# A change to a kernel

A Trainium2 kernel in raw Bass. Each change is traced through the code before it is run; then its result is given, and at the end why.

## The inputs

From the reference program:

~~~python
D_MODEL = 1024
BATCH = 1
SEQ = 512
DEPTH = 1
A_HEADS = 4
A_HEAD_DIM = 128
IDX_HEADS = 8
IDX_DIM = 64
TOPK_MAX = 256
B_HEADS = 4
B_KEY_DIM = 128
B_VAL_DIM = 128
B_CHUNK = 64
C_HEADS = 4
C_Q_RANK = 384
C_KV_RANK = 256
C_NOPE = 128
C_ROPE = 64
C_V = 128
ROPE_THETA = 10000.0
REL_BUCKETS = 32
REL_MAX_DIST = 128
D_FF = -(-8 * D_MODEL // (3 * 256)) * 256
QBLOCK = 128
EPS = 1e-6
N_BRANCH = 3
NEG_BIG = -1e30
LB_FLOOR = 1e-30
A_WIDTH = A_HEADS * A_HEAD_DIM
B_WIDTH = B_HEADS * B_VAL_DIM
C_WIDTH = C_HEADS * C_V
IN_SPLITS = (A_HEADS * A_HEAD_DIM, A_HEAD_DIM, A_HEAD_DIM,
             IDX_HEADS * IDX_DIM, IDX_DIM, IDX_HEADS,
             B_HEADS * B_KEY_DIM, B_HEADS * B_KEY_DIM,
             B_HEADS * B_VAL_DIM, B_HEADS * B_VAL_DIM,
             C_Q_RANK, C_KV_RANK, C_ROPE,
             N_BRANCH * D_MODEL)
IN_COLS = sum(IN_SPLITS)
ATTN_WIDTH = 512
N_HEADS = 8
HEAD_DIM = 64
N_KV_GROUPS = 2
HEADS_PER_GROUP = N_HEADS // N_KV_GROUPS
def setup_inputs(seed=0):
    out = dict(first_inputs(seed))
    for name, value in second_inputs(seed + 1).items():
        if name != "x":
            out[name + "_2"] = value
    return out
def setup_inputs(seed=0):
    import zlib
    import numpy as np
    out = dict(_drawn_inputs(seed))
    spreads = {}
    factors = {'mla_q_norm': 8.0,
     'mla_kv_norm': 8.0,
     'hgrn_out_norm': 8.0,
     'attn_norm': 4.16,
     'ffn_norm': 5.251,
     'final_norm': 2.828,
     'b_ada_2': 8.0,
     'norm_g_2': 8.0,
     'q_norm_g_2': 8.0,
     'k_cmp_norm_g_2': 8.0,
     'k_slc_norm_g_2': 8.0,
     'k_win_norm_g_2': 8.0,
     'cmp_pos_k_2': 8.0,
     'cmp_pos_v_2': 8.0,
     'cmp_w1_k_2': 5.345,
     'cmp_w2_k_2': 5.165,
     'ssm_a_re_2': 64.0,
     'ssm_a_im_2': 64.0,
     'ssm_log_dt_2': 64.0,
     'ssm_b_re_2': 64.0,
     'ssm_b_im_2': 64.0,
     'ssm_c_re_2': 64.0,
     'ssm_c_im_2': 64.0,
     'glu_w_2': 3.237,
     'glu_b_2': 180.244}
    for name, (base, spread) in spreads.items():
        noise = np.random.default_rng([zlib.crc32(name.encode()), seed]).standard_normal(out[name].shape)
        drawn = base * np.exp(spread * noise) if base else spread * noise
        out[name] = __import__('jax').numpy.asarray(drawn.astype(out[name].dtype))
    for name, factor in factors.items():
        out[name] = (out[name] * factor).astype(out[name].dtype)
    return out
~~~

## The kernel

This version passes the check below. Parts that the changes do not touch are left out, as marked.

~~~python
import itertools
import math
import numpy as np
from concourse import mybir
F32 = mybir.dt.float32
I32 = mybir.dt.int32
BF16 = mybir.dt.bfloat16
F32R = mybir.dt.float32r
ALU = mybir.AluOpType
ACT = mybir.ActivationFunctionType
AX = mybir.AxisListType
P = 128
T = 512
NT = T // P
D = 1024
KD = D // P
NEG = -1e30
TAKEN = -3e38
EPS = 1e-6
CHUNK = 2048
SLOTS = 4
# ... lines 22 to 30 left out
STEPS_N = T // STEP
# ... lines 32 to 36 left out
LOG_FLOOR = math.log(1e-30)
# ... lines 38 to 45 left out
def constants():
# ... lines 47 to 65 left out
    tt = np.arange(T).reshape(NT, P).T[:, :, None]
# ... lines 67 to 71 left out
    c["misc"] = np.tile(np.array([-0.5, EPS, math.pi / 2, -LOG_FLOOR], np.float32), (P, 1))
# ... lines 73 to 151 left out
    at = {n: i for i, (n, _) in enumerate(plan())}
# ... lines 153 to 238 left out
    at, out = 0, {}
# ... lines 240 to 246 left out
    def up(self, sem, name=None, by=1):
        n = self.count[sem.name] = self.count.get(sem.name, 0) + by
        if name is not None:
            assert name not in self.named, name
            self.named[name] = n
        return n
    def at(self, name):
        return self.known[name] if self.known is not None else 1
def two_blocks_kernel(nc, wstream, ssm, xT, consts, small, pos_row, pos_col, pos_key, gated, outT, known):
    tally = Tally(known)
    up, at = tally.up, tally.at
# ... lines 258 to 269 left out
    wide = sb("wide", 5760)
    work = sb("work", 4608)
# ... lines 272 to 279 left out
    stat = sb("stat", 512)
# ... lines 281 to 285 left out
    work_r, tiles_r = rounded("work", 4608), rounded("tiles", 22 * T)
    X = x_sb[:, :].rearrange("p (k t) -> p k t", k=KD)
    H = h_sb[:, :].rearrange("p (k t) -> p k t", k=KD)
# ... lines 289 to 292 left out
    def con(name):
        a, b = coff[name]
        return cst[:, a:b]
    def sm(name):
        a, b = soff[name]
        return sml[:, a:b]
    ident, ones, causal = con("ident"), con("ones"), con("causal")
    FIRST = coff["misc"][1]
    score = nc.alloc_psum_tensor("score", [P, 4 * T], F32)
    sums_ = nc.alloc_psum_tensor("sum", [P, 2 * T], F32)
    U = [nc.alloc_psum_tensor(f"turn{i}", [P, T], F32) for i in range(2)]
    S = [score[:, z * T:(z + 1) * T] for z in range(2)]
    G = [sums_[:, T:2 * T], score[:, 2 * T:3 * T], score[:, 3 * T:4 * T]]
    O = [sums_[:, 0:T]]
    PAIR = [score[:, 0:2 * T], score[:, 2 * T:4 * T]]
    OUT = [sums_[:, 0:T], sums_[:, T:2 * T]]
    def part(t, a, n, **shape):
        v = t[:, a:a + n]
        return v.rearrange("p (k t) -> p k t", **shape) if shape else v
# ... lines 312 to 327 left out
    REL = [part(wide, 5376 + 24 * v, 24).bitcast(BF16) for v in range(2)]
    KEYSTEP, KEYSIGN = part(wide, 5120, P), part(wide, 5248, P)
    STEP_OF = ("dve", "act", "pool", "act")
    EIGHTHS = [(key, o) for key in range(NT) for o in range(8)]
    BIAS_BANKS = [[S[0], S[1]], [U[0], U[1]]]
    def STEPS(i, by):
        return part(work, ((2, 4)[by == "pool"] + i % 2) * T, T)
    def SIGNS(n):
        return part(work, (1, 6, 7, 8)[n // 2 % 4] * T + n % 2 * 256, 256).bitcast(BF16)
# ... lines 337 to 342 left out
    LOGITS = [part(work, 4 * T, T), part(work, 5 * T, T)]
# ... lines 344 to 356 left out
    ROOT_FFN = part(work, 5 * T, T)
    HIDDEN_EARLY = 10
    HIDDEN_HEAD = [part(work_r, 8 * T, T), part(wide_r, 10 * T, T)] + [H_HEAD[:, k, :] for k in range(KD)]
    HIDDEN_HEAD += [H_REST[:, k, :] for k in range(KD)] + XG_HEAD[0:4]
    TL_REST = tiles_r[:, :].rearrange("p (k t) -> p k t", k=22)
    SIDE = [3, 5, 6, 3]
    IN_TURNS = [(z, b4) for b4 in range(4) for z in range(2)]
    ADA = part(rows, 0, 3 * D)
    MIX = [0, 1, 2, 3, 4, 18, 19, 20]
    OUT_HEAD = {9 + i: H_REST[:, i, :] for i in range(KD)}
    OUT_HEAD.update({5 + i: part(work_r, (6 + i) * T, T) for i in range(3)})
    OUT_HEAD[8] = part(wide_r, 10 * T, T)
    SQ = [part(wide, (8 + z) * T, T) for z in range(2)] + [part(work, z * T, T) for z in (6, 7, 2, 3)]
    DIAG = [part(work, 4 * T, T), part(work, 5 * T, T)]
    SILU_C, MOD, GAIN2, POSB = stat[:, 192:200], stat[:, 200:224], stat[:, 224:232], stat[:, 232:240]
    R2 = part(wide, 0, NT * 1048, k=NT)
    KT2 = part(rows, 0, 4 * T, k=4)
    HIDK = part(rows, 2048, P, k=2)
    HIDV = part(rows, 2176, 512).rearrange("p (k g n) -> p k g n", k=2, g=2)
    def HROW(kv):
        return part(work, 8 * T + 256 * (kv == "v"), 256)
    CB = {kv: part(heads, 2048 * i, 32 * 2 * NCMP, k=32) for i, kv in enumerate("kv")}
    KC2, KCB, VB = part(rows, 2688, 256, k=2), part(rows, 2944, 128, k=2), TL[:, 0, :]
# ... lines 380 to 391 left out
    ATT = part(work, 0, 4 * T, k=NT)
    def K2(i):
        return part(work, 4 * T + i * T, T, k=NT)
    GB = [part(wide, 4712 + 32 * z, 32, k=NT) for z in range(3)]
    KCRAW = part(work, 4 * T + 4 * T + 2 * 256 - P, P)
    QR = part(work, 0, 4 * T, k=NT)
    GLUB = stat[:, 236:240]
    U_BY_STEP = part(work, 0, 4 * T, k=4)
# ... lines 400 to 403 left out
    B0 = [v.rearrange("p (j c) -> p j c", j=16) for v in (cst[:, coff["reset"][0]:coff["reset"][1]], part(wide, 4200, T))]
    CK = [v.rearrange("p (j a c) -> p j a c", j=16, a=STEP + 1) for v in (part(rows, 0, 2560), part(heads, 0, 2560))]
    TOEP = nc.alloc_sbuf_tensor_at("toep", [P, 16 * P], F32, offset=base["probs"])[:, :].rearrange("p (j c) -> p j c", j=16)
    SSM_D = prow[:, :].bitcast(F32)
    def SSM(name, b=0):
        if name in ("t1", "t2", "wr", "wi"):
            return {"t1": part(rows, 2560, T), "t2": part(heads, 2560, T), "wr": part(heads, 3072, T), "wi": part(heads, 3584, T)}[name]
        return part(work, (("sr", "si", "sin", "cos").index(name) * 2 + b % 2) * T, T)
    def by_tile(v):
# ... lines 413 to 419 stand in the diff
    slot_in = [sem(f"slot{i}_in") for i in range(SLOTS)]
    gemm_full, gemm_done = sem("gemm_full"), sem("gemm_done")
    score_full, score_done = sem("score_full"), sem("score_done")
    turn_full, turn_done = sem("turn_full"), sem("turn_done")
    sum_full, sum_done = sem("sum_full"), sem("sum_done")
    signs_used, steps_used, pool_used = sem("signs_used"), sem("steps_used"), sem("pool_used")
    bias_done = sem("bias_done")
    heads_used, cmp_used = sem("heads_used"), sem("cmp_used")
    spilled, x_back = [sem(f"spilled{z}") for z in range(2)], sem("x_back")
    act_step, dve_step, pool_step = sem("act_step"), sem("dve_step"), sem("pool_step")
    ssm_in, b0_in, u4_in, toep_in, y_in, stored = sem("ssm_in"), sem("b0_in"), sem("u4_in"), sem("toep_in"), sem("y_in"), sem("stored")
    y_full, y_done = sem("y_full"), sem("y_done")
    chunks = [(n, columns_of(parts)) for n, parts in plan()]
    chunk_at = {n: i for i, (n, _) in enumerate(chunks)}
# ... lines 434 to 454 left out
    for i, (n_, k_) in enumerate(BESIDE):
# ... lines 456 to 468 left out
    with block:
        @block.sync
        def _(sp):
            sp.dma_start(sml[:, 0:KD], small[:, 0:KD]).then_inc(gain_in, 16)
            sp.dma_start(x_sb[:, 0:2 * T], xT[:, 0:2 * T]).then_inc(x_in[0], 16)
            for i, (name, cols) in enumerate(chunks):
                if i == 1:
                    for z in range(1, 4):
                        sp.dma_start(x_sb[:, 2 * T * z:2 * T * (z + 1)], xT[:, 2 * T * z:2 * T * (z + 1)]).then_inc(x_in[z], 16)
                    sp.dma_start(cst[:, 0:FIRST], consts[:, 0:FIRST]).then_inc(first_in, 16)
                if i == 2:
                    sp.dma_start(sml[:, KD:], small[:, KD:]).then_inc(small_in, 16)
                if i == 3:
                    sp.dma_start(cst[:, FIRST:], consts[:, FIRST:]).then_inc(const_in, 16)
                    sp.dma_start(prow[:, :], pos_row).then_inc(pos_in, 16)
# ... lines 484 to 490 stand in the diff
                        sp.dma_start(CK[z][:, :, 0, :], ssm[:, (2 + z) * T:(3 + z) * T].rearrange("p (j c) -> p j c", j=16)).then_inc(ssm_in, 16)
                    for z in range(2):
                        sp.dma_start(B0[z], ssm[:, z * T:(z + 1) * T].rearrange("p (j c) -> p j c", j=16)).then_inc(b0_in, 16)
                if name == "cmp_k2":
                    sp.wait_ge(y_done, 4)
                    for r in range(4):
                        for m in range(STEP):
                            sp.dma_start(tiles[32 * r:32 * r + 32, 14 * T:18 * T].rearrange("p (k a m) -> p k a m", k=4, a=STEP)[:, :, m, :],
                                         U4[32 * m:32 * m + 32, r:16:4, :]).then_inc(y_in, 16)
                if i >= SLOTS:
                    last = chunks[i - SLOTS][0]
                    sp.wait_ge(*used(last))
                if name == "rows2_w":
                    sp.wait_ge(gemm_done, at("have u"))
                    for r in range(4):
                        for m in range(STEP):
                            sp.dma_start(U4[32 * m:32 * m + 32, r:16:4, :], U_BY_STEP[32 * r:32 * r + 32, :, m * P:(m + 1) * P]).then_inc(u4_in, 16)
                if name[:3] == "gin":
                    j = int(name[4:])
                    for z in range(2):
                        sp.wait_ge(spilled[z], 16 * (2 * j + 2))
                    sp.dma_start(chunk(name).rearrange("p (b t) -> p b t", b=4),
                                 gated[4 * j:4 * j + 4].rearrange("b p t -> p b t")).then_inc(slot_in[i % SLOTS], 16)
                    continue
                sp.dma_start(ring[:, (i % SLOTS) * CHUNK:(i % SLOTS) * CHUNK + cols],
                             wstream[i, :, 0:cols]).then_inc(slot_in[i % SLOTS], 16)
            sp.wait_ge(dve_step, at("out 3"))
            sp.dma_start(outT[:, 0:4 * T], x_sb[:, 0:4 * T]).then_inc(stored, 16)
            for j in range(4, KD):
                sp.wait_ge(turn_done, at(f"added out {j}"))
                sp.dma_start(outT[:, j * T:(j + 1) * T], x_sb[:, j * T:(j + 1) * T]).then_inc(stored, 16)
            sp.wait_ge(stored, 16 * 5)
        @block.tensor
        def _(pe):
            seen, sums = set(), [0]
# ... lines 526 to 531 left out
            def gemm_bank():
                n = tally.count.get("gemm_full", 0)
                if n >= 3:
                    pe.wait_ge(gemm_done, n - 2)
                return G[n % 3]
# ... lines 537 to 541 left out
            def turn_bank():
                n = tally.count.get("turn_full", 0)
                if n >= 2:
                    pe.wait_ge(turn_done, n - 1)
                return U[n % 2]
            def sum_bank():
                n = sums[0]
                sums[0] += 1
                if n >= 1:
                    pe.wait_ge(sum_done, n)
                return O[0]
# ... lines 553 to 573 left out
            def split_tile(out, name, c, acts, ready=None, halves=False):
                n = len(acts)
                for k, (ah, ar) in enumerate(acts):
# ... lines 577 to 579 left out
                    last = any(c0 + k_ == at_c + P for _, c0, k_ in piece_of[name])
# ... lines 581 to 649 left out
            def spread(name, i=0):
                b = turn_bank()
                pe.wait_ge(dve_step, at(f"diagonal {name}"))
                pe.matmul(b[:, :], ones, DIAG[i], start=True, stop=True).then_inc(turn_full, 1)
                up(turn_full)
# ... lines 655 to 668 left out
            def attention(name, heads, query, key, value, width, masked=None, beside=None):
                items = [(n, h) for n in range(NT) for h in range(heads)]
                last = len(items)
                for i in range(last + 3):
# ... lines 673 to 694 left out
                    if 2 <= i <= last + 1:
# ... lines 696 to 698 left out
                        pe.wait_ge(turn_done, at(f"{name} probsT {i - 2}"))
# ... lines 700 to 703 left out
                        mm.then_inc(sum_full, 1)
# ... lines 705 to 733 left out
            pe.wait_ge(gemm_done, at("tile ik 0"))
# ... lines 735 to 751 left out
            for h in range(4):
                q, k = TL[:, 9 + h, :], TL[:, h, :]
                pe.wait_ge(gemm_done, at("tile bq 3"))
                pe.wait_ge(act_step, at("keys rec"))
# ... lines 756 to 775 left out
                pe.wait_ge(turn_done, at(f"rec weights {h}"))
                pe.wait_ge(gemm_done, at("have bi"))
# ... lines 778 to 780 left out
                mm.then_inc(sum_full, 1)
# ... lines 782 to 787 left out
            pe.wait_ge(turn_done, at("ckvT"))
# ... lines 789 to 810 left out
            pe.wait_ge(turn_done, at("qpeT"))
            pe.wait_ge(gemm_done, at("have vc"))
# ... lines 813 to 818 left out
            pe.wait_ge(turn_done, tally.count["turn_full"])
            pe.wait_ge(score_done, tally.count["score_full"])
            pe.wait_ge(sum_done, sums[0])
            for i, (key, o) in enumerate(EIGHTHS):
                if i == 0:
                    pe.wait_ge(score_done, tally.count["score_full"])
                elif i == 1:
                    pe.wait_ge(turn_done, tally.count["turn_full"])
                else:
                    pe.wait_ge(bias_done, i - 1)
                for g in range(4 * o, 4 * o + 4):
                    by = STEP_OF[g % 4]
                    pe.wait_ge(*{"act": (act_step, at(f"signs {i} {g}") if by == "act" else 0), "dve": (dve_step, at(f"steps {i}")),
# ... lines 832 to 873 left out
            pe.wait_ge(dve_step, at("summed ffn"))
            for n in range(NT):
                mm = pe.matmul(b[:, n:n + 1], XG_SQUARE[0][:, n * P:(n + 1) * P], ones[:, 0:1], start=True, stop=True)
            mm.then_inc(score_full, 1)
            up(score_full, "full sums ffn")
            for j in range(1, NFF):
                b = gemm_bank()
                split_product(b[:, :], f"ff_{j}", 0, acts).then_inc(gemm_full, 1)
                up(gemm_full, f"full ff gate {j}")
                if j == 1:
                    b = sum_bank()
                    pe.wait_ge(dve_step, at("diagonal ffn"))
                    pe.matmul(b[:, :], ones, DIAG[0], start=True, stop=True).then_inc(sum_full, 1)
                    up(sum_full, "full spread ffn")
                b = turn_bank()
# ... lines 889 to 898 left out
            for j in range(8):
                b = turn_bank()
                for z in range(2):
                    for mm in split_down(b[:, :], j, z):
                        pass
                    if z == 0:
                        tally.named[f"used down_{j}_0"] = tally.count["turn_full"] + 1
                mm.then_inc(turn_full, 1)
                up(turn_full)
                tally.named[f"used down_{j}_1"] = tally.count["turn_full"]
            b = turn_bank()
# ... lines 910 to 932 stand in the diff
                b = gemm_bank()
                for jj in range(4):
                    mm = pe.transpose(b[:, jj * P:(jj + 1) * P], BT[z][:, 4 * b4 + jj, :], ident)
                mm.then_inc(gemm_full, 1)
                up(gemm_full)
            def out_weights():
                pe.wait_ge(dve_step, at("ssm matrices"))
                pe.wait_ge(b0_in, 32)
                for b4 in range(4):
                    b = gemm_bank()
# ... lines 943 to 951 left out
            for b4 in range(5):
                if b4 < 4:
                    for z in range(2):
                        b = turn_bank()
                        pe.wait_ge(gemm_done, at(f"in weights {z} {b4}"))
# ... lines 957 to 964 left out
                if b4 >= 1:
                    i = b4 - 1
                    b = O[0]
                    pe.wait_ge(*((y_done, i) if i else (sum_done, sums[0])))
                    pe.wait_ge(toep_in, 16 * (STEP - 1))
                    pe.wait_ge(dve_step, at(f"states {i}"))
                    sr, si = by_tile(SSM("sr", i)), by_tile(SSM("si", i))
# ... lines 972 to 1016 left out
            def hidden_out(kv):
                b = turn_bank()
                pe.wait_ge(turn_done, at(f"hidden T {kv}"))
# ... lines 1020 to 1027 left out
            def compressed_scores():
                pe.wait_ge(turn_done, at("kcT"))
# ... lines 1030 to 1043 left out
            def compressed_sums(n):
                b = turn_bank()
                pe.wait_ge(turn_done, at(f"cmp probsT {n // 2}"))
# ... lines 1047 to 1051 left out
            def pair_scores(p):
                a_, n, h = ITEMS[2 * p]
                cols, j = (n + 1) * P, h // 2
                if p == 0:
                    pe.wait_ge(turn_done, at("qrT 3"))
                elif p == 1:
                    pe.wait_ge(gemm_done, at("hidden v"))
# ... lines 1059 to 1078 left out
            def pair_sums(i):
                a_, n, h = ITEMS[i]
                g, at_v = h // 4, 640 + 256 * a_
                if h % 4 == 0:
                    if i < 8:
                        pe.wait_ge(*((y_done, 4) if i == 0 else (gemm_done, at("hidden v"))))
                    else:
                        pe.wait_ge(sum_done, at(f"pair o {i - 5}"))
                pe.wait_ge(turn_done, at(f"pair probsT {i}"))
# ... lines 1088 to 1090 left out
                mm.then_inc(sum_full, 1)
# ... lines 1092 to 1140 left out
            for j in range(4, 8):
                split_product(turn_bank()[:, :], f"wout2_{j // 2}", j % 2 * KD * P, acts).then_inc(turn_full, 1)
                up(turn_full)
        @block.scalar
        def _(act):
            def step(ins, name=None, sem_=act_step):
                n = up(sem_, name)
                ins.then_inc(sem_, 1)
                act.wait_ge(sem_, n)
            drained = [0]
            def drain(out, name=None, func=ACT.Identity, bias=0.0, scale=1.0, cols=T, rows_=P, src=None):
                n = drained[0]
                drained[0] += 1
# ... lines 1154 to 1156 left out
            def attention_exp(name, heads, logits=None, beside=None):
                for i in range(NT * heads):
# ... lines 1159 to 1163 left out
                    if h == 0 and n >= 2:
                        act.wait_ge(sum_done, at(f"{name} o {n - 2}"))
                    src = S[(at(f"full {name} score {i}") - 1) % 2][:, 0:cols] if logits is None else logits(i, cols)
                    step(act.activation(probs[:, i % 2 * T:i % 2 * T + cols], src, ACT.Exp,
                                        bias=stat[:, 8 + i % 2:9 + i % 2], scale=1.0 if logits is None else -1.0,
# ... lines 1169 to 1187 left out
            def sums_out(name, n=NT):
                step(act.activation(SC["c"][:, 0:1], con("misc")[:, 1:2], ACT.Sqrt))
                k = drained[0]
                drained[0] += 1
# ... lines 1192 to 1224 left out
            act.wait_ge(dve_step, at("rstd attn"))
            for n in range(NT):
                drain(ROW[:, n, 0:200], "have av" if n == NT - 1 else None, scale=ROOT[:, n:n + 1], cols=200)
# ... lines 1228 to 1262 left out
            def drains1():
# ... lines 1264 to 1267 left out
                for i in range(4):
                    k = drained[0]
                    drained[0] += 1
# ... lines 1271 to 1320 left out
            def rec_ends(h):
                act.wait_ge(dve_step, at(f"rec args {h}"))
                step(act.activation(REC_E[1], REC_E[1], ACT.Exp))
                if h:
                    act.wait_ge(dve_step, at(f"rec scaled {h - 1} {LEVELS - 1}"))
                step(act.activation(REC_E[0], TL[:, 5 + h, :], ACT.Exp), f"rec ends {h}")
            def rec_squares(h):
                act.wait_ge(sum_full, at(f"full rec o {h}"))
# ... lines 1329 to 1331 left out
            def latent_normed(i):
                v, n = (CQ, CKV)[i // NT], i % NT
                if i == 0:
                    act.wait_ge(pool_step, at("rstd latents"))
# ... lines 1336 to 1369 left out
            def signs(i):
                key, o = EIGHTHS[i]
                for g in range(4 * o, 4 * o + 4):
                    if STEP_OF[g % 4] == "act":
# ... lines 1374 to 1376 left out
                        step(act.activation(SIGNS(n)[:, 0:T - key * P], prow[:, key * P:].bitcast(F32), ACT.Sign,
                                            bias=KEYSIGN[:, 32 * key + g:32 * key + g + 1]), f"signs {i} {g}")
# ... lines 1379 to 1400 left out
            act.wait_ge(dve_step, at("dsa done"))
# ... lines 1402 to 1411 left out
            for j in range(8):
                if j < 7:
                    weight_heads()
                act.wait_ge(turn_done, at(f"added ffn {j}"))
                step(act.activation(XG_HEAD[j], X[:, j, :], ACT.Identity, scale=sm("g_ffn")[:, j:j + 1]), f"head ffn {j}")
                square(f"ffn {j}", XG_SQUARE[j], X[:, j, :])
            weight_heads()
            step(act.activation(SC["c"][:, 0:1], con("misc")[:, 1:2], ACT.Sqrt))
            act.wait_ge(score_full, at("full sums ffn"))
            b = S[(at("full sums ffn") - 1) % 2]
            step(act.activation(ROOT, b[:, 0:NT], ACT.Sqrt, bias=con("misc")[:, 1:2], scale=1.0 / D), "root ffn")
            step(act.activation(MEAN[:, 0:NT], b[:, 0:NT], ACT.Identity, bias=con("misc")[:, 1:2], scale=1.0 / D), "mean ffn", score_done)
            for j in range(NFF):
                if j >= 2:
                    act.wait_ge(turn_done, at(f"ff {j - 2}"))
                drained[0] += 1
                act.wait_ge(dve_step, at(f"ff scaled {j}"))
                step(act.activation(part(work, j % 2 * T, T), part(work, (2 + j % 2) * T, T), ACT.Tanh, scale=0.5), f"ff gate {j}", gemm_done)
# ... lines 1430 to 1432 left out
                if j == 7:
                    step(act.activation(SC["dt"], sm("log_dt"), ACT.Exp), "dt")
                if j == 10:
                    act.wait_ge(dve_step, at("ssm turn"))
                    step(act.activation(SC["v"], SC["rho"], ACT.Exp, scale=float(STEP)))
                    step(act.activation(SC["rho"], SC["rho"], ACT.Exp), "rho")
                    step(act.activation(SC["s"], SC["t"], ACT.Sin, scale=TWO_PI_IN))
                    step(act.activation(SC["h"], SC["t"], ACT.Sin, scale=TWO_PI_IN / 2))
                    step(act.activation(SC["c"], SC["t"], ACT.Abs))
                    step(act.activation(SC["c"], SC["c"], ACT.Sin, scale=-TWO_PI_IN, bias=con("misc")[:, 2:3]), "ssm trig")
            act.wait_ge(*used(f"ff_{NFF - 1}"))
            for k in range(HIDDEN_EARLY, NFF):
                act.wait_ge(turn_done, at(f"ff {k}"))
                head(f"hidden {k}", HIDDEN_HEAD[k], TL[:, k, :])
            for j in range(8):
                if j < 7:
                    weight_heads(4)
                act.wait_ge(turn_done, at(f"added final {j}"))
                if j >= 3:
                    act.wait_ge(dve_step, at(f"summed final {j - 2}"))
# ... lines 1453 to 1471 stand in the diff
                def project2(tiles_):
                    for n, i in tiles_:
                        dst, src = (U_BY_STEP[:, i, :] if n == "u" else TL[:, dest2[n] + i, :]), None
                        if n in ("u", "zs"):
                            dst = dst.rearrange("p (a m) -> p m a", a=STEP)
                            src = lambda g: g[:, :].rearrange("p (m a) -> p m a", a=STEP)
                        drain(dst, f"have {n}" if i == 3 else f"have {n} {i}", scale=scale2.get(n, 1.0), src=src)
# ... lines 1479 to 1489 left out
            def waves(b):
                act.wait_ge(dve_step, at(f"phases {b}"))
                step(act.activation(SSM("sin", b), SSM("cos", b), ACT.Sin, scale=TWO_PI_IN))
                step(act.activation(SSM("cos", b), SSM("cos", b), ACT.Abs))
                step(act.activation(SSM("cos", b), SSM("cos", b), ACT.Sin, scale=-TWO_PI_IN, bias=con("misc")[:, 2:3]), f"waves {b}")
            def gelu(b):
                act.wait_ge(y_full, b + 1)
# ... lines 1497 to 1502 stand in the diff
            waves(0)
            for b4 in range(4):
                if b4 == 0:
                    for k in range(4):
                        drain(TOEP[0:32, 4 * k:4 * k + 4, :], "out weights" if k == 3 else None,
                              src=lambda g: g[0:32, :].rearrange("p (j c) -> p j c", j=4))
# ... lines 1509 to 1522 left out
            for j in range(4):
                drain(H[:, 4 + j, :], f"glu {j}", func=ACT.Tanh, scale=0.5, bias=GLUB[:, j:j + 1])
# ... lines 1525 to 1534 left out
            for i, (a_, n, h) in enumerate(ITEMS):
# ... lines 1536 to 1539 left out
                if h % 4 == 0 and i >= 16:
                    act.wait_ge(sum_done, at(f"pair o {i - 13}"))
                step(act.activation(PROB(i)[:, 0:cols], PAIR_OF(p)[:, i % 2 * T:i % 2 * T + cols], ACT.Exp,
                                    bias=stat[:, 8 + i % 4:9 + i % 4], scale=1.0,
# ... lines 1544 to 1550 left out
                if i in (42, 44, 46, 48):
                    if i == 42:
                        act.wait_ge(turn_done, at("cmp added 3"))
# ... lines 1554 to 1560 left out
        def _(dve):
            def step(ins, name=None, sem_=dve_step):
                n = up(sem_, name)
                ins.then_inc(sem_, 1)
                dve.wait_ge(sem_, n)
            turned = [0]
            def split(name, x, head, rest):
                dve.wait_ge(act_step, at(f"head {name}"))
                tt(rest, x, head.bitcast(F32), ALU.subtract, f"split {name}")
            rested = [0]
            def weight_rests(n=1, upto=None):
                for p in range(rested[0], rested[0] + n if upto is None else upto):
                    name, c, cols = pieces[p]
                    dve.wait_ge(act_step, at(f"head {p}"))
# ... lines 1575 to 1578 left out
            def rstd(mean, root):
                z = SC["t"][:, 0:NT]
                step(dve.reciprocal(root, root))
                step(dve.tensor_tensor(z, root, root, ALU.mult))
                step(dve.tensor_tensor(z, z, mean, ALU.mult))
                step(dve.tensor_scalar(z, z, -0.5, 1.5, ALU.mult, ALU.add))
                step(dve.tensor_tensor(root, root, z, ALU.mult))
            def diagonal(name, v, i=0):
                step(dve.tensor_tensor(part(DIAG[i], 0, T, k=NT), ident.unsqueeze(1).broadcast_to([P, NT, P]),
                                       v.unsqueeze(2).broadcast_to([P, NT, P]), ALU.mult), f"diagonal {name}")
            def scale_by_spread(name, gain, dst, mark, then=None):
                m = turned[0]
                turned[0] += 1
                dve.wait_ge(turn_full, m + 1)
                for k in range(KD):
                    step(dve.scalar_tensor_tensor(out=dst[:, k, :], in0=X[:, k, :], scalar=gain(k), in1=U[m % 2][:, :],
                                                  op0=ALU.mult, op1=ALU.mult), f"{mark} {name} {k}")
                    if k == KD - 1:
                        step(dve.memset(stat[:, 60:61], 0.0), None, turn_done)
                    if then is not None:
                        then(k)
            def rms_scale(name, gain, heads, before=None):
                dve.wait_ge(act_step, at(f"root {name}"))
                dve.wait_ge(gemm_done, at(f"mean {name}"))
# ... lines 1603 to 1612 left out
            def add_squares(name, k, acc, x, last):
                dve.wait_ge(act_step, at(f"squared {name} {k}"))
                tt(acc, acc, x, ALU.add, last)
            def take_turn(name, dst, scalar=None, cols=T, rows_=P, view=None, eng=None):
                n = turned[0]
                turned[0] += 1
                dve.wait_ge(turn_full, n + 1)
                src = U[n % 2][0:rows_, 0:cols]
                if view is not None:
                    src = view(src)
                if scalar is None:
                    ins = dve.tensor_copy(dst, src)
                else:
                    ins = dve.tensor_scalar(dst, src, scalar, None, ALU.mult)
                step(ins, name, turn_done)
            def attention_max(name, heads, finish, take_o=None, biased=None, beside=None):
                items = [(n, h) for n in range(NT) for h in range(heads)]
                last = len(items)
                for i in range(last + 3):
# ... lines 1632 to 1645 left out
                    if 1 <= i <= last:
                        n, h = items[i - 1]
                        if i - 1 >= 2:
                            dve.wait_ge(sum_full, at(f"{name} summed {i - 3}"))
# ... lines 1650 to 1655 left out
            def small_rstd(name, mean, n):
                step(dve.tensor_scalar(mean, mean, 1.0 / n, EPS, ALU.mult, ALU.add), f"mean {name}")
                dve.wait_ge(pool_step, at(f"rstd {name}"))
            def tt(out, a, b, op, name=None):
                step(dve.tensor_tensor(out, a, b, op), name)
            def ts(out, a, s1, s2, o1, o2=None, name=None):
                step(dve.tensor_scalar(out, a, s1, s2, o1, *([o2] if o2 is not None else [])), name)
            def stt(out, a, s_, b, o1, o2, name=None, sem_=dve_step):
                step(dve.scalar_tensor_tensor(out=out, in0=a, scalar=s_, in1=b, op0=o1, op1=o2), name, sem_)
            def sum_out(fill, write):
                dve.wait_ge(sum_full, at(fill))
                write(O[0])
            def probs_over_sums(name, dst, heads):
                def finish(n):
                    last = (n + 1) * heads - 1
                    dve.wait_ge(score_done, at(f"{name} probs {last}"))
                    r = stat[:, 16 + (n % 2) * 8:16 + (n % 2) * 8 + heads]
                    step(dve.reciprocal(r, r))
                    dve.wait_ge(sum_full, at(f"{name} summed {last}"))
# ... lines 1675 to 1688 left out
            for k in range(KD):
                dve.wait_ge(act_step, at(f"head raw {k}"))
                stt(RAW_REST[:, k, :], X[:, k, :], sm("g_attn")[:, k:k + 1], RAW_HEAD[:, k, :].bitcast(F32), ALU.mult, ALU.subtract, f"split raw {k}")
                if k == 1:
                    weight_rests(2)
                    dve.wait_ge(act_step, at("squared attn 0"))
# ... lines 1695 to 1700 left out
            dve.wait_ge(gemm_done, at("have av"))
# ... lines 1702 to 1731 left out
            for i in range(TOPK // 8):
# ... lines 1733 to 1735 left out
                if i == 7:
                    dve.wait_ge(act_step, at("rec ln"))
# ... lines 1738 to 1741 left out
            dve.wait_ge(act_step, at("rec floor"))
# ... lines 1743 to 1750 left out
            dve.wait_ge(gemm_done, at("tile bq 3"))
            dve.wait_ge(act_step, at("keys rec"))
# ... lines 1753 to 1758 left out
            def rec_cross(h):
                dve.wait_ge(act_step, at(f"rec ends {h}"))
# ... lines 1761 to 1766 left out
            def rec_mean(h):
                r = stat[:, 32 + h:48:4]
                dve.wait_ge(act_step, at(f"squared rec {h}"))
                ts(r, r, EPS, None, ALU.add, name=f"mean rec {h}")
            def rec_normed(h):
                dve.wait_ge(pool_step, at(f"rstd rec {h}"))
# ... lines 1773 to 1778 left out
            for h in range(4):
# ... lines 1780 to 1797 left out
                if h:
                    dve.wait_ge(sum_full, at(f"full rec o {h - 1}"))
# ... lines 1800 to 1803 left out
                for l in range(LEVELS):
# ... lines 1805 to 1807 left out
                    dve.wait_ge(act_step, at(f"rec e {h} {l}"))
# ... lines 1809 to 1816 left out
                    if h == 1 and l < 4:
                        dve.wait_ge(gemm_done, at(f"tanh bg {l}"))
# ... lines 1819 to 1821 left out
                    if (h, l) == (2, 5):
                        dve.wait_ge(act_step, at("squared latents"))
# ... lines 1824 to 1859 left out
            dve.wait_ge(act_step, at("trig"))
# ... lines 1861 to 1869 left out
            dve.wait_ge(gemm_done, at("have qpe"))
# ... lines 1871 to 1928 left out
            dve.wait_ge(act_step, at("tanh c"))
# ... lines 1930 to 1985 left out
            def raw_rest(k):
                dve.wait_ge(act_step, at(f"head ffn {k}"))
                stt(H_REST[:, k, :], X[:, k, :], sm("g_ffn")[:, k:k + 1], XG_HEAD[k].bitcast(F32), ALU.mult, ALU.subtract, f"split ffn {k}")
            def squares_ffn(k):
                if k == 1:
                    raw_rest(0)
                    dve.wait_ge(act_step, at("squared ffn 0"))
# ... lines 1993 to 1995 left out
            dve.wait_ge(act_step, at("root ffn"))
            dve.wait_ge(score_done, at("mean ffn"))
            rstd(MEAN[:, 0:NT], ROOT)
            diagonal("ffn", ROOT)
            dve.wait_ge(sum_full, at("full spread ffn"))
            step(dve.tensor_copy(ROOT_FFN, O[0][:, :]), None, sum_done)
            c = SC
            def ssm_turns():
                dve.wait_ge(act_step, at("dt"))
# ... lines 2005 to 2017 left out
            def ssm_scalars():
                dve.wait_ge(act_step, at("ssm trig"))
# ... lines 2020 to 2037 left out
            for j in range(NFF):
# ... lines 2039 to 2042 left out
                dve.wait_ge(gemm_done, at(f"ff gate {j}"))
# ... lines 2044 to 2052 left out
                if j in ADA_AT:
# ... lines 2054 to 2057 left out
                    for z in range(2):
                        k, done = 2 * (i % 4) + z, (f"used {name}", None)[1 - z]
                        if k == 0:
                            ts(acc, w[:, z, :], SILU_C[:, k:k + 1], None, ALU.mult, name=done)
                        else:
                            stt(acc, w[:, z, :], SILU_C[:, k:k + 1], acc, ALU.mult, ALU.add, done)
                    if i == 11:
                        step(dve.memset(stat[:, 60:61], 0.0), "ada summed")
# ... lines 2066 to 2075 left out
            def cols32(name):
                return SSM(name).rearrange("p (j c) -> p j c", j=16)
            def fold_out_weights():
                t1, t2, c0, c1 = cols32("t1"), cols32("t2"), CK[0][:, :, 0, :], CK[1][:, :, 0, :]
                tt(t1, c1, over(c["ki"]), ALU.mult)
                tt(t2, c0, over(c["ki"]), ALU.mult)
                tt(c0, c0, over(c["kr"]), ALU.mult)
                tt(c0, c0, t1, ALU.subtract)
                tt(c1, c1, over(c["kr"]), ALU.mult)
                stt(c1, c1, -1.0, t2, ALU.mult, ALU.subtract)
            def next_out_weights(k):
                t1, t2 = cols32("t1"), cols32("t2")
                before, after = [[CK[z][:, :, k + e, :] for z in range(2)] for e in range(2)]
                for z, op in ((0, ALU.add), (1, ALU.subtract)):
                    tt(t1, before[z], over(c["x"]), ALU.mult)
                    tt(t2, before[1 - z], over(c["y"]), ALU.mult)
                    tt(after[z], t1, t2, op)
            def next_in_weights(a):
                t1, t2 = cols32("t1"), cols32("t2")
                before, after = [[BK[z][:, :, a - e, :] for z in range(2)] for e in range(2)]
                for z, op in ((0, ALU.subtract), (1, ALU.add)):
                    tt(t1, before[z], over(c["x"]), ALU.mult)
                    tt(t2, before[1 - z], over(c["y"]), ALU.mult)
                    tt(after[z], t1, t2, op)
# ... lines 2100 to 2126 stand in the diff
            tally.named["in matrices"] = tally.count[dve_step.name]
# ... lines 2128 to 2133 stand in the diff
                t1, t2, r = by_tile(SSM("t1")), by_tile(SSM("t2")), by_tile(SSM("cos", b))
                hi, lo = [c[n][:, 4 * b:4 * b + 4].unsqueeze(2).broadcast_to([P, 4, STEPS_N]) for n in ("hi", "lo")]
                m = con("time").unsqueeze(1).broadcast_to([P, 4, STEPS_N])
                tt(t1, m, hi, ALU.mult)
                ts(t2, t1, ROUND, ROUND, ALU.add, ALU.subtract)
                tt(t1, t1, t2, ALU.subtract)
                tt(t2, m, lo, ALU.mult)
                tt(t1, t1, t2, ALU.add)
                ts(r, t1, 0.5, -0.5, ALU.min, ALU.max, name=f"phases {b}")
# ... lines 2143 to 2149 stand in the diff
                dve.wait_ge(act_step, at(f"waves {b}"))
                m = turned[0]
                turned[0] += 2
                br, bi_ = U[m % 2][:, :], U[(m + 1) % 2][:, :]
                dve.wait_ge(turn_full, m + 2)
                tt(wr, br, c_, ALU.mult)
                tt(t1, bi_, s_, ALU.mult)
                tt(wr, wr, t1, ALU.add)
                step(dve.tensor_tensor(t1, br, s_, ALU.mult), None, turn_done)
                step(dve.tensor_tensor(wi, bi_, c_, ALU.mult), None, turn_done)
                tt(wi, wi, t1, ALU.subtract)
                for jj in range(4):
                    rho = c["v"][:, 4 * b + jj:4 * b + jj + 1].broadcast_to([P, STEPS_N])
                    for w in (by_tile(wr)[:, jj, :], by_tile(wi)[:, jj, :]):
                        step(dve.tensor_tensor_scan(w, rho, w, 0.0, ALU.mult, ALU.add))
# ... lines 2165 to 2167 left out
                tt(t1, wi, s_, ALU.mult)
                tt(sr, sr, t1, ALU.subtract)
                tt(si, wr, s_, ALU.mult)
                tt(t1, wi, c_, ALU.mult)
                tt(si, si, t1, ALU.add, f"states {b}")
                if b + 2 < 4:
                    phases(b + 2)
            dve.wait_ge(gemm_done, at("have rows2"))
            ts(stat[:, 64:128], sm("g_q"), 0.125, None, ALU.mult)
            NORMED = (("q", 0, 8, stat[:, 64:128], 128), ("ksl", 512, 2, sm("g_ks"), 160), ("kwn", 768, 2, sm("g_kw"), 168))
            for name, c0, heads_, gain, c1 in NORMED:
                sq = part(work, 4 * T, NT * heads_ * 64, k=NT)
                v = R2[:, :, c0:c0 + heads_ * 64]
                tt(sq, v, v, ALU.mult)
                r = stat[:, c1:c1 + NT * heads_]
                step(dve.tensor_reduce(r, sq.rearrange("p n (h d) -> p n h d", h=heads_), AX.X, ALU.add))
                ts(r, r, 1.0 / 64, EPS, ALU.mult, ALU.add, name=f"mean {name}")
            for name, c0, heads_, gain, c1 in NORMED:
                v, r = R2[:, :, c0:c0 + heads_ * 64], stat[:, c1:c1 + NT * heads_]
                dve.wait_ge(pool_step, at(f"rstd {name}"))
# ... lines 2188 to 2213 left out
            dve.wait_ge(gemm_done, at("have vcr 0"))
            blocks("k", 0)
            blocks("v", 1)
            dve.wait_ge(act_step, at("tanh zs"))
# ... lines 2218 to 2232 left out
            for j in range(4):
                dve.wait_ge(gemm_done, at(f"glu {j}"))
# ... lines 2235 to 2242 left out
            dve.wait_ge(act_step, at("branch gates"))
# ... lines 2244 to 2251 left out
            def compressed(p):
# ... lines 2253 to 2268 left out
                if p == 2:
# ... lines 2270 to 2277 left out
                    dve.wait_ge(pool_step, at("rstd kc"))
# ... lines 2279 to 2294 left out
                if p == CMP_AT + 4:
                    dve.wait_ge(act_step, at("cmp exp"))
# ... lines 2297 to 2311 left out
            def pair_finish(i):
# ... lines 2313 to 2318 left out
                dve.wait_ge(sum_full, at(f"pair summed {i}"))
# ... lines 2320 to 2326 left out
            def attention_rest(n):
                cols = slice(n * P, (n + 1) * P)
                dve.wait_ge(act_step, at(f"head attn T {n}"))
# ... lines 2330 to 2339 left out
            for p in range(32 + 2):
# ... lines 2341 to 2352 left out
                if 1 <= p <= 32:
                    for i in (2 * p - 2, 2 * p - 1):
                        if i >= 4:
                            dve.wait_ge(sum_full, at(f"pair summed {i - 4}"))
# ... lines 2357 to 2369 left out
                if p == 7:
                    dve.wait_ge(act_step, at("tanh za"))
# ... lines 2372 to 2381 left out
        def _(pool):
            def step(ins, name=None):
                n = up(pool_step, name)
                ins.then_inc(pool_step, 1)
                pool.wait_ge(pool_step, n)
            pool.wait_ge(const_in, 16)
            half = con("misc")[:, 0:1]
            for name, v in (("rec 0", stat[:, 32:48:4]), ("rec 1", stat[:, 33:48:4]), ("latents", stat[:, 48:56]), ("rec 2", stat[:, 34:48:4]),
# ... lines 2390 to 2401 left out
                pool.wait_ge(dve_step, at(f"mean {name}"))
# ... lines 2403 to 2433 left out
~~~

## The check

Each version is built for the chip and then run in the instruction-level simulator with its race detector on. The run must end, and the outputs must be finite and agree with the reference within bounds. A version can fail by a data race, a semaphore race, a deadlock, NaN or inf, wrong values, a read of memory that it has not written, or a refusal by the build. The simulator fills memory that was never written with NaN and refuses most reads of bytes that still belong to an earlier tile.

## Change 1, to the kernel above

~~~diff
--- before.py
+++ after.py
@@ -413,7 +413,8 @@
         return v.rearrange("p (j m) -> p j m", j=4)
     SC = {n: stat[:, 240 + 16 * i:256 + 16 * i] for i, n in enumerate(
         ("dt", "turn", "hi", "lo", "rho", "t", "u", "s", "c", "h", "x", "y", "den", "kr", "ki", "v"))}
-    MEAN, ROOT, MEAN2, ROOT2 = SC["dt"][:, 0:8], SC["rho"][:, 0:4], SC["u"][:, 0:4], SC["s"][:, 0:4]
+    MEAN, ROOT = SC["dt"][:, 0:8], SC["rho"][:, 0:4]
+    EPS2, RSTD2, RSTD_FINAL = stat[:, 61:62], part(work, 4 * T, T), part(wide, 4816, T)
     def sem(name):
         return nc.alloc_semaphore(name)
     gain_in, first_in, const_in, small_in, pos_in, x_in = sem("gain_in"), sem("first_in"), sem("const_in"), sem("small_in"), sem("pos_in"), [sem(f"x{i}_in") for i in range(4)]
@@ -484,7 +485,6 @@
                     sp.dma_start(pcol[:, :], pos_col).then_inc(pos_in, 16)
                     sp.dma_start(pkey[:, :], pos_key).then_inc(pos_in, 16)
                 if name == "rows2_s":
-                    sp.wait_ge(gemm_full, at("full sums final"))
                     sp.wait_ge(turn_full, at("full ada"))
                     for z in range(2):
                         sp.dma_start(BK[z][:, :, STEP - 1, :], ssm[:, z * T:(z + 1) * T].rearrange("p (j c) -> p j c", j=16)).then_inc(ssm_in, 16)
@@ -910,23 +910,19 @@
             pe.wait_ge(dve_step, at("ada summed"))
             for i in range(24):
                 if i == 16:
-                    sums_b = gemm_bank()
-                    pe.wait_ge(dve_step, at("summed final"))
-                    pe.wait_ge(act_step, at("squared block2 7"))
-                    for z in range(2):
-                        for n in range(NT):
-                            for last, sq in enumerate((SQ[z], SQ[4 + z])):
-                                mm = pe.matmul(sums_b[:, NT * z + n:NT * z + n + 1], sq[:, n * P:(n + 1) * P], ones[:, 0:1], start=not last, stop=bool(last))
-                    mm.then_inc(gemm_full, 1)
-                    up(gemm_full, "full sums final")
+                    sums_b = sum_bank()
+                    pe.wait_ge(dve_step, at("summed block2"))
+                    pe.matmul(sums_b[:, :], ones, SQ[2], start=True, stop=True).then_inc(sum_full, 1)
+                    up(sum_full, "full sums block2")
                 mm = pe.matmul(b[:, i:i + 1], ADA[:, i * P:(i + 1) * P], ones[:, 0:1], start=True, stop=True)
             mm.then_inc(turn_full, 1)
             up(turn_full, "full ada")
-            spread("block2", 0)
             first = feature_units("proj2", PROJ2, lambda k: H[:, k, :], ready=(act_step, [f"normed block2 {k}" for k in range(KD)]))
             units = itertools.chain(*[row_units(f"rows2_{n}", width(parts), H) for n, parts in ROWS2], first)
             run(first, 4)
-            spread("final", 1)
+            b = turn_bank()
+            pe.matmul(b[:, :], ones, SQ[0], start=True, stop=True).then_inc(turn_full, 1)
+            up(turn_full, "full sums final")
             pe.wait_ge(dve_step, at("in matrices"))
             for z, b4 in IN_TURNS:
                 run(units, 1)
@@ -1453,19 +1449,12 @@
                 square(f"final {j}", SQ[2 * (j % 2) + 2 if j else 0], X[:, j, :])
                 square(f"block2 {j}", SQ[2 * (j % 2) + 3 if j else 1], X[:, j, :], sm("g_final")[:, j:j + 1])
             step(act.activation(SC["c"][:, 0:1], con("misc")[:, 1:2], ACT.Sqrt))
-            k = drained[0]
-            drained[0] += 1
-            act.wait_ge(gemm_full, k + 1)
-            step(act.activation(MEAN[:, 0:NT], G[k % 3][:, 0:NT], ACT.Identity, bias=con("misc")[:, 1:2], scale=1.0 / D))
-            step(act.activation(MEAN[:, NT:2 * NT], G[k % 3][:, NT:2 * NT], ACT.Identity, scale=1.0 / D), "mean final", gemm_done)
-            act.wait_ge(dve_step, at("mean block2"))
-            step(act.activation(ROOT2, MEAN2, ACT.Sqrt), "root block2")
+            act.wait_ge(sum_full, at("full sums block2"))
+            step(act.activation(RSTD2, O[0][:, :], ACT.Sqrt, bias=EPS2, scale=1.0 / D), "root block2")
             for k in range(KD):
                 act.wait_ge(turn_done, at("modulation"))
                 act.wait_ge(dve_step, at(f"scaled block2 {k}"))
                 step(act.activation(H[:, k, :], H[:, k, :], ACT.Identity, bias=MOD[:, k:k + 1]), f"normed block2 {k}")
-                if k == 2:
-                    step(act.activation(ROOT, MEAN[:, 0:NT], ACT.Sqrt), "root final")
             scale2 = {"za": 0.5, "zs": 0.25}
             dest2 = {"kcr": 0, "vcr": 1, "u": 2, "za": 6, "zs": 10}
             def drains2():
@@ -1497,6 +1486,8 @@
                 step(act.activation(TL[:, 2 + b, :], O[0][:, :], ACT.Gelu_apprx_tanh), f"y gelu {b}", y_done)
             for _ in range(4):
                 next(units)
+            act.wait_ge(turn_full, at("full sums final"))
+            step(act.activation(RSTD_FINAL, U[(at("full sums final") - 1) % 2][:, :], ACT.Sqrt, bias=con("misc")[:, 1:2], scale=1.0 / D), "root final")
             for z, b4 in IN_TURNS:
                 next(units)
                 drain(BT[z][:, 4 * b4:4 * b4 + 4, :], f"in weights {z} {b4}", src=lambda g: g[:, :].rearrange("p (j n) -> p j n", j=4))
@@ -2100,27 +2091,27 @@
             def squares_final(k):
                 if k == 1:
                     dve.wait_ge(act_step, at("squared block2 0"))
-                if k < KD - 1:
-                    add_squares("final", k, SQ[0], SQ[2 * (k % 2) + 2], None)
-                    add_squares("block2", k, SQ[1], SQ[2 * (k % 2) + 3], "summed final" if k == KD - 2 else f"summed final {k}")
+                add_squares("final", k, SQ[0], SQ[2 * (k % 2) + 2], None)
+                add_squares("block2", k, SQ[1], SQ[2 * (k % 2) + 3], "summed final" if k == KD - 1 else f"summed final {k}")
             add_to_x(lambda j: 0.5, "final", before=4, squared=squares_final)
-            dve.wait_ge(gemm_done, at("mean final"))
-            stt(MEAN2, MEAN[:, 0:NT], EPS, MEAN[:, NT:2 * NT], ALU.mult, ALU.add, "mean block2")
+            step(dve.memset(EPS2, EPS * EPS))
+            stt(SQ[2], SQ[0], EPS, SQ[1], ALU.mult, ALU.add, "summed block2")
+            def rstd_tile(root, z, sums, eps, done):
+                step(dve.reciprocal(root, root))
+                tt(z, root, root, ALU.mult)
+                stt(z, sums, D * eps, z, ALU.add, ALU.mult, None, done)
+                ts(z, z, -0.5 / D, 1.5, ALU.mult, ALU.add)
+                tt(root, root, z, ALU.mult)
             dve.wait_ge(act_step, at("root block2"))
-            rstd(MEAN2, ROOT2)
-            diagonal("block2", ROOT2, 0)
+            rstd_tile(RSTD2, SQ[5], O[0][:, :], EPS * EPS, sum_done)
             m = turned[0]
             turned[0] += 1
             dve.wait_ge(turn_full, m + 1)
             step(dve.tensor_tensor(MOD, U[m % 2][:, 0:24], sm("b_ada"), ALU.add), "modulation", turn_done)
             stt(GAIN2, MOD[:, 8:16], 1.0, sm("g_2"), ALU.add, ALU.mult)
             tt(GAIN2, GAIN2, sm("g_final"), ALU.mult)
-            scale_by_spread("block2", lambda k: GAIN2[:, k:k + 1], H, "scaled")
-            dve.wait_ge(act_step, at("root final"))
-            rstd(MEAN[:, 0:NT], ROOT)
-            diagonal("final", ROOT, 1)
-            rstd_final = part(wide, 4816, T)
-            take_turn(None, rstd_final)
+            for k in range(KD):
+                stt(H[:, k, :], X[:, k, :], GAIN2[:, k:k + 1], RSTD2, ALU.mult, ALU.mult, f"scaled block2 {k}")
             dve.wait_ge(ssm_in, 64)
             for a in (3, 2, 1):
                 next_in_weights(a)
@@ -2128,6 +2119,10 @@
             fold_out_weights()
             for a in range(4):
                 next_out_weights(a)
+            m = turned[0]
+            turned[0] += 1
+            dve.wait_ge(act_step, at("root final"))
+            rstd_tile(RSTD_FINAL, SSM("t1"), U[m % 2][:, :], EPS, turn_done)
             step(dve.memset(TOEP, 0.0))
             tt(SSM_D.rearrange("p (j c) -> p j c", j=16), con("same").unsqueeze(1).broadcast_to([P, 16, 32]), over(sm("ssm_d")), ALU.mult, "ssm matrices")
             def phases(b):
@@ -2143,7 +2138,7 @@
             phases(0)
             phases(1)
             for k in range(KD):
-                stt(X[:, k, :], X[:, k, :], sm("g_final")[:, k:k + 1], rstd_final, ALU.mult, ALU.mult)
+                stt(X[:, k, :], X[:, k, :], sm("g_final")[:, k:k + 1], RSTD_FINAL, ALU.mult, ALU.mult)
             for b in range(4):
                 s_, c_, t1, wr, wi = SSM("sin", b), SSM("cos", b), SSM("t1"), SSM("wr"), SSM("wi")
                 sr, si = SSM("sr", b), SSM("si", b)
~~~

### Trace

1. The hunks in order:
- Names: MEAN2 and ROOT2 go. EPS2 is `stat[:, 61:62]`, RSTD2 is work 4T..5T (2048..2560), RSTD_FINAL is wide 4816..5328.
- Sync: `sp.wait_ge(gemm_full, at("full sums final"))` is removed before the BK, CK and B0 loads.
- Tensor: the sums group leaves the gemm bank. Block2's sum goes through O[0] (sum_full, sum_done), and the final sum goes into a turn bank after `run(first, 4)`. Both spreads are gone.
- Scalar: the MEAN drains go. Two Sqrt activations now read O[0] and a U bank.
- Vector: the squares run through k = 7, "summed block2" lands in SQ[2], rstd_tile runs twice, and H is scaled directly by RSTD2.

2. Names and operands. Is EPS2 written before the scalar engine reads it? `step(dve.memset(EPS2, EPS * EPS))` precedes "summed block2". PE waits for that mark before its matmul, and the activation waits on `sum_full, at("full sums block2")`. The chain closes. `stt(z, sums, D * eps, z, ...)` has one PSUM tensor (O[0] or U) and one SBUF tensor, within the limit of one PSUM tensor input. Each new matmul writes [128, 512] fp32, which is one bank.

3. Does the sum start with all squares in? `squares_final` has lost the guard `if k < KD - 1`, so k = 7 adds SQ[4] to SQ[0] and SQ[5] to SQ[1], naming "summed final". `add_squares` waits on `squared final 7` and `squared block2 7`, replacing the wait removed from PE. SQ[2] (work 6T) was last read as a square at k = 6, so storing the block2 sum there destroys nothing pending.

4. O[0]. `sum_bank()` waits for every earlier sum_done. The scalar engine reads O[0] first. The vector engine waits for "root block2" and then reads it in the `stt` that increments sum_done. The next writer, the y group at i = 0, waits `(sum_done, sums[0])`, whose count includes the new group. No two engines meet in that bank on the printed lines.

5. Gemm and turn counters. PE drops one gemm group and the scalar engine drops one `drained[0]` increment, so n % 3 still agrees on both sides. Turn groups fall from three (ada, block2, final) to two. The vector side takes two as well: the ada read, then `m = turned[0]` before "root final". That read has no turn_full wait of its own. The scalar engine waited on `turn_full, at("full sums final")` before producing "root final", so the data is there and the two readers are in sequence.

6. Can the engines block one another? PE needs "normed block2 k" for `run(first, 4)`. These need "scaled block2 k" and "modulation", which need "root block2" and "full ada", both issued earlier on PE. The scalar engine drains four units before its wait on "full sums final", which PE issues right after those units. The vector engine waits for "root final" only after "in matrices" is reached, so `pe.wait_ge(dve_step, at("in matrices"))` is not held by it. No cycle appears.

7. SBUF reuse. SQ[0] is wide 8T..9T, columns 4096..4608. SQ[1] is 4608..5120. B0[1] is `part(wide, 4200, T)`, columns 4200..4712. So the second B0 load overwrites 408 columns of SQ[0] (4200..4607) and 104 of SQ[1]. What now holds that DMA until SQ[0] has been read?

8. On sync at "rows2_s", the remaining line is `sp.wait_ge(turn_full, at("full ada"))`. BK, CK and then `sp.dma_start(B0[z], ...)` follow with no wait between them. PE's order is: block2 sum at i = 16; the rest of ada, which fires "full ada"; `run(first, 4)`; then `pe.matmul(b[:, :], ones, SQ[0], ...)`. The last read of SQ[0] is thus after "full ada", with four projection units between.

9. Could another wait cover it? SQ[1] is covered: its last reader is the vector `stt` "summed block2", which PE waits for before finishing ada. That same `stt` read of SQ[0] is covered too, but PE's own read is not. The slot wait `sp.wait_ge(*used(last))` for chunk rows2_s comes after the loads. The previous chunk's slot wait concerns a chunk five places back. The full plan is left out. For such a wait to help, that chunk's use would have to follow the SQ[0] matmul on PE, meaning a chunk consumed among the later units. `units` puts the rows2 units after that matmul, and a chunk five ahead of rows2_s would have to be one of them. R2's row has 1048 columns in all, of which c0 puts q at 0..511, ksl from 512 and kwn from 768; at 8 contraction tiles the q part is 4096 ring columns. Five rows2 chunks before rows2_s do not fit that layout.

10. What happens in time? After "full ada", PE still waits for "normed block2" marks, that is, the modulation, eight scalings and eight bias activations, and then runs four projection units. The Trainium skill puts a DMA's fixed cost near 2 µs, so the B0 load would probably land before PE reads SQ[0]. Nothing orders the pair either way. The removed wait named "full sums final" on gemm_full, which formerly followed PE's reads of both SQ[0] and SQ[1]. Its replacement on turn_full was not put at this place.

11. Other new storage. RSTD2 at work 4T is next used as SSM("sin", 0), written by waves after phases, later than all scalings on the vector queue, whose `step` waits for each. RSTD_FINAL at 4816 lies past B0[1]'s end, 4712, and past GB's end, 4808. SQ[1], which it overlaps, was consumed by "summed block2". `SSM("t1")` is rows 2560..3072, part of ADA, whose last read is before "full ada". These hold.

12. Weighing: the unordered pair is PE's read of SQ[0] and the DMA write of B0[1] at wide columns 4200..4607. It exists on every schedule, and the detector should report it. Wrong final rstd values would be the later consequence. The forecast is a data race.

Verdict before the run: it fails with a data race (chance of passing: 4 in 100).

### Result

The version failed with a data race.

~~~text
RaceCondition: Single-core race (core 0)
READ(wide) without proper synchronization with prior op WRITE(wide) that updates b0_in to 32, but this READ only waited on b0_in >= 0. The prior op is SDMA packets on HWDGE queue of SP (qSPDynamicHW) engines 0,1,2,3,4,5,6,7,8,9,10,11,12,13,14,15 (#119 on engine 0).
Prior Instruction I-292 :  SP DMACopy out=[dt.float32@wide_set+4200:[[5760, 128], [1, 512]]] in=[dt.float32@ssm_set+512:[[2048, 128], [1, 512]]] queue=qSPDynamicHW mode=Copy oob_is_err=True cce_op=AluOpType.bypass single_packet=False ant_dge_precooked=True  update:S[b0_in]+=16
Current Instruction I-5968 :  PE Matmult wait:S[turn_done]>=155 out=[dt.float32@turn0_set:[[512, 128], [1, 512]]] in=[dt.float32@wide_set+4096:[[5760, 128], [1, 512]], dt.float32@cst_set+128:[[2629, 128], [1, 128]]] start_tensor_calc=True stop_tensor_calc=True tile_size=(128, 128) tile_position=(0, 0)  update:S[turn_full]++1
~~~

## Trying a fix

Steps 7 to 9 found this fault: I-292 is the load of `B0[1]` at `wide` 4200, I-5968 is PE's `SQ[0]` read from 4096, and sync's wait on "full ada" precedes that read. Sync must wait for the matmul's own `turn_full` mark, "full sums final".

~~~diff
--- before.py
+++ after.py
@@ -486,5 +486,5 @@
                     sp.dma_start(pkey[:, :], pos_key).then_inc(pos_in, 16)
                 if name == "rows2_s":
-                    sp.wait_ge(turn_full, at("full ada"))
+                    sp.wait_ge(turn_full, at("full sums final"))
                     for z in range(2):
                         sp.dma_start(BK[z][:, :, STEP - 1, :], ssm[:, z * T:(z + 1) * T].rearrange("p (j c) -> p j c", j=16)).then_inc(ssm_in, 16)
~~~

The mark is a later count on the same semaphore, so it covers the ada reads as well as PE's read of `SQ[0]`. The new risk is a deadlock: the wait now also spans `run(first, 4)`, whose chunks must precede rows2_s in the left-out plan. PE consumes those units before any rows2 unit, so that order is likely. A second race in left-out storage such as `BK` could still have been hidden, but a pass is expected. Chance of passing: 87 in 100.

The patched version passed the check.

The run confirms that waiting for "full sums final" ends the reported race, with no deadlock; it was not run on a chip. It cures the fault but adds more order than needed: the `BK` and `CK` loads and the rows2_s weights now also wait past `run(first, 4)`. Keeping the wait on "full ada" where it was and adding the new wait just before the load of `B0[1]` should spare `BK` and `CK`; this was not run, and for `BK` it rests on storage in left-out lines. The chunk order was a guess at left-out lines.

## Why change 1 failed

A read and a later write of the same bytes on different engines need a wait between them. The rule comes from the message and the code; the Trainium skill's architecture overview agrees that engines synchronize only through semaphores. Before the change, the removed `gemm_full` wait protected these lines, and so did the kept wait on "full ada", since PE then read `SQ[0]` before that mark; the change moved the read behind it.

A chip could compute wrong values (not run): if the load lands before PE reads `SQ[0]`, columns 104..511 of the final sums are sums of `B0` data.

The trace in hindsight. The forecast was right, and steps 7 and 8 decided it. Step 9 argued about slot waits from a chunk plan that is left out, and said so; the message settles it, since no such wait ordered the pair. Step 10's guess that the load would probably land first agrees with the message, which lists the DMA as the prior op. The checks of O[0], the turn counts, blocking and RSTD storage (steps 4, 5, 6 and 11) stand in code that the patched version keeps; its one new wait on sync lies outside step 6's argument, and the run showed no deadlock from it. Step 6 has one slip: "root block2" is not issued on PE but is a mark of the scalar engine, and what PE issues earlier is the matmul it waits for, "full sums block2".

To carry over. When a change moves a buffer's last read later on one engine or drops a wait from the DMA that reuses part of that memory, compare the column ranges and check that some wait of the DMA's issuer, ahead of the DMA, is met only after the new last read.
